# A change to a kernel

A Trainium2 kernel in Tile. Each change is traced through the code before it is run; then its result is given, and at the end why.

## The inputs

From the reference program:

~~~python
D_MODEL = 1024
BATCH = 1
SEQ = 1024
DEPTH = 1
MEM_LEN = 256
N_MLSTM_HEADS = 4
MLSTM_HEAD_DIM = 128
MLSTM_WIDTH = N_MLSTM_HEADS * MLSTM_HEAD_DIM
CONV_WIDTH = 4
MLSTM_CHUNK = 128
N_DIFF_HEADS = 4
DIFF_QK_DIM = 64
DIFF_V_DIM = 2 * DIFF_QK_DIM
DIFF_WIDTH = N_DIFF_HEADS * DIFF_V_DIM
Q_BLOCK = 128
N_MEM_HEADS = 4
MEM_HEAD_DIM = 128
MEM_WIDTH = N_MEM_HEADS * MEM_HEAD_DIM
MIX_WIDTH = MLSTM_WIDTH + DIFF_WIDTH + MEM_WIDTH
IN_WIDTHS = (MLSTM_WIDTH, MLSTM_WIDTH, MLSTM_WIDTH,
             2 * N_DIFF_HEADS * DIFF_QK_DIM, 2 * N_DIFF_HEADS * DIFF_QK_DIM, DIFF_WIDTH, DIFF_WIDTH,
             MEM_WIDTH, MEM_WIDTH)
IN_WIDTH = 4608
NORM_EPS = 1e-6
kernel_name = 'hybrid_mlstm_diffattn_memxattn'
_first_inputs = setup_inputs
_narrow_inputs = setup_inputs
~~~

The reference program's inputs, by name, type and shape:

~~~text
x: float32 [1, 1024, 1024]
mem: float32 [1, 256, 1024]
norm_g: float32 [1, 1024]
w_in: float32 [1, 1024, 4608]
conv_w: float32 [1, 4, 512]
conv_b: float32 [1, 512]
wq_m: float32 [1, 4, 128, 128]
wk_m: float32 [1, 4, 128, 128]
wv_m: float32 [1, 4, 128, 128]
w_if: float32 [1, 1536, 8]
b_if: float32 [1, 8]
mnorm_g: float32 [1, 512]
skip_m: float32 [1, 512]
lam_q1: float32 [1, 64]
lam_k1: float32 [1, 64]
lam_q2: float32 [1, 64]
lam_k2: float32 [1, 64]
dnorm_g: float32 [1, 512]
mem_norm_g: float32 [1, 1024]
w_mem_kv: float32 [1, 1024, 1024]
w_out: float32 [1, 1536, 1024]
final_g: float32 [1024]
~~~

## The kernel

This version passes the check below. Parts that the changes do not touch are left out, as marked.

~~~python
from contextlib import ExitStack
import concourse.bass as bass
import concourse.tile as tile
from concourse import mybir
from concourse.masks import make_identity
from concourse._compat import with_exitstack
F32 = mybir.dt.float32
F32R = mybir.dt.float32r
BF16 = mybir.dt.bfloat16
AF = mybir.ActivationFunctionType
ALU = mybir.AluOpType
AX = mybir.AxisListType
P = 128
S = 1024
D = 1024
NB = 8
H = 4
EPS = 1e-6
NEG = -1.0e30
LAM_INIT = 0.2
CS = float(P) ** -0.5
POOL_LO = ("wkm0", "wkm1")
BUFS = {"h": 16, "w": 8, "g": 5, "qk": 14, "vd": 4, "p": 4, "pT": 2}
WIDE = ("qk",)
C_XM, C_OM, C_ZM, C_QD, C_KD, C_VD, C_ZD, C_QC, C_ZC = [512 * i for i in range(9)]
@with_exitstack
def hybrid_layer(ctx: ExitStack, tc: tile.TileContext, x, mem, norm_g, w_in, conv_w, conv_b, wq_m, wk_m,
                 wv_m, w_if, b_if, mnorm_g, skip_m, lam_q1, lam_k1, lam_q2, lam_k2, dnorm_g, mem_norm_g,
                 w_mem_kv, w_out, final_g, out):
    nc = tc.nc
    act, dve, pool, pe = nc.scalar, nc.vector, nc.gpsimd, nc.tensor
    load = nc.sync.dma_start
    store = nc.sync.dma_start
    x, mem, w_in, w_mem_kv, w_out, out = x[0], mem[0], w_in[0], w_mem_kv[0], w_out[0], out[0]
    cst = ctx.enter_context(tc.tile_pool(name="cst", bufs=1))
    sm = ctx.enter_context(tc.tile_pool(name="sm", bufs=3))
    ps = ctx.enter_context(tc.tile_pool(name="ps", bufs=2, space=bass.MemoryType.PSUM))
    dr = ctx.enter_context(tc.tile_pool(name="dr", bufs=1, space=bass.MemoryType.DRAM))
    big = ctx.enter_context(tc.tile_pool(name="big", bufs=1))
    def slot(tag, name, dt=F32, n=1024):
        tile_ = big.tile([P, max(n, 1032) if tag in WIDE else n], dt, tag=tag, bufs=BUFS[tag], name=name)
        return tile_[:, :n] if tag in WIDE else tile_
    def half(name):
        return slot("g", name, n=512)
    def pj(name):
        return ps.tile([P, 512], F32, tag="pj", name=name)
    def po(name):
        return ps.tile([P, 512], F32, tag="o", name=name)
    def pbig(name):
        return ps.tile([P, 1024], F32, tag="s", name=name)
    act.preload_act_table_set("natural_log_exp_and_others")
    ident = cst.tile([P, P], F32, name="ident")
    make_identity(nc, ident)
    identb = cst.tile([P, P], BF16, name="identb")
    dve.tensor_copy(out=identb, in_=ident)
    maskb = cst.tile([P, P], BF16, name="maskb")
    dve.memset(maskb, 0.0)
    pool.affine_select(out=maskb, in_=maskb, pattern=[[-1, P]], compare_op=ALU.is_ge, fill=NEG, base=0,
                       channel_multiplier=1)
    mhalf = cst.tile([P, 8], F32, name="mhalf")
    dve.memset(mhalf, -0.5)
    def rsqrt_mean(dst, ssq, n, width, tag):
        t = sm.tile([P, 8], F32, tag="rs", name=f"rs_{tag}")
        dve.tensor_scalar(out=t[:, :width], in0=ssq, scalar1=1.0 / n, scalar2=EPS, op0=ALU.mult, op1=ALU.add)
        pool.tensor_tensor(out=dst, in0=t[:, :width], in1=mhalf[:, :width], op=ALU.pow)
    def split(dst_hi, dst_lo, src):
        act.activation(dst_hi, src, AF.Copy)
        dve.tensor_tensor(out=dst_lo, in0=src, in1=dst_hi.bitcast(F32), op=ALU.subtract)
    def split_w(hi, lo, raw, lo_eng=None):
        pool.tensor_scalar(out=hi, in0=raw, scalar1=1.0, scalar2=0.0, op0=ALU.mult, op1=ALU.add)
        (lo_eng or dve).tensor_tensor(out=lo, in0=raw, in1=hi.bitcast(F32), op=ALU.subtract)
    def sigmoid(dst, src, tmp):
        act.activation(tmp, src, AF.Exp, scale=-1.0)
        act.activation(tmp, tmp, AF.Ln, bias=1.0)
        act.activation(dst, tmp, AF.Exp, scale=-1.0)
    stream, raws = [], {}
    def plan_w(src, c0, tag, wide=False, wtag="w", rtag="w"):
        v = src.rearrange("(k p) c -> p k c", p=P)
        for g in range(2 if wide else 1):
            ap = v[:, 4 * g:4 * g + 4, c0:c0 + 256] if wide else v[:, :, c0:c0 + P]
            stream.append((f"{tag}{g}" if wide else tag, ap, 4 if wide else 8, wtag, rtag))
    for h in range(H):
        plan_w(w_mem_kv, h * P, f"wkm{h}")
    for cg in range(2):
        plan_w(w_mem_kv, 512 + 256 * cg, f"wvm{cg}", True, "qk")
    for h in range(H):
        plan_w(w_in, C_QC + h * P, f"wqc{h}")
        plan_w(w_in, C_ZC + h * P, f"wzc{h}")
    for h in range(H):
        plan_w(w_in, C_XM + h * P, f"wxm{h}")
    for cg in range(2):
        plan_w(w_in, C_OM + 256 * cg, f"wom{cg}", True)
    for h in range(H):
        plan_w(w_in, C_ZM + h * P, f"wzm{h}")
    for cg in range(2):
        plan_w(w_in, C_VD + 256 * cg, f"wvd{cg}", True)
    for n_, h in (("q", 0), ("k", 0), ("q", 1), ("k", 1), ("z", 0), ("q", 2), ("k", 2), ("z", 1), ("q", 3), ("k", 3), ("z", 2),
                  ("z", 3)):
        plan_w(w_in, {"q": C_QD, "k": C_KD, "z": C_ZD}[n_] + h * P, f"w{n_}d{h}")
    def fetch_w(n):
        while len(raws) < min(n, len(stream)):
            tag, ap, kk, _, rtag = stream[len(raws)]
            raw = raws[tag] = slot(rtag, f"{tag}r")
            load(out=raw.rearrange("p (k c) -> p k c", k=kk), in_=ap)
    def load_w(tag):
        i = [e[0] for e in stream].index(tag)
        fetch_w(i + 1 + {"wzc0": 1, "wqc1": 1, "wzc1": 0}.get(tag, 2))
        kk, wtag = stream[i][2:4]
        hi, lo = [slot(wtag, f"{tag}{part}", F32R) for part in range(2)]
        split_w(hi, lo, raws[tag], pool if tag in POOL_LO else None)
        return [v.rearrange("p (k c) -> p k c", k=kk) for v in (hi, lo)]
    def load_w256(tag):
        return [load_w(f"{tag}{g}") for g in range(2)]
    def hT_ap(t, k, part, c0, n):
        return hT[t, k // 2, part][:, k % 2, c0:c0 + n]
    def proj_T_steps(w, t, tag):
        acc = pj(tag)
        n = 0
        for k in range(8):
            for wp, hp in ((0, 0), (0, 1), (1, 0)):
                pe.matmul(acc, lhsT=w[wp][:, k, :], rhs=hT_ap(t, k, hp, 0, 512), start=n == 0, stop=n == 23)
                n += 1
                yield
        return acc
    def run(steps):
        while True:
            try:
                next(steps)
            except StopIteration as e:
                return e.value
    def proj_T(w, t, tag):
        return run(proj_T_steps(w, t, tag))
    def proj_N(w2, b, tag):
        acc = pj(tag)[:, :256]
        n = 0
        for k in range(8):
            for hp, wp in ((0, 0), (0, 1), (1, 0)):
                pe.matmul(acc, lhsT=hT_ap(b // 4, k, hp, (b % 4) * P, P), rhs=w2[k // 4][wp][:, k % 4, :],
                          start=n == 0, stop=n == 23)
                n += 1
        return acc
    Y = dr.tile([NB, P, 12, P], F32, name="Yd")
    def store_y(kt, t, ap):
        store(out=Y[4 * t:4 * t + 4, :, kt, :].rearrange("b p s -> p b s"),
              in_=ap.rearrange("p (b s) -> p b s", b=4))
    def norm_transpose(src, blocks, g_, tag, sink):
        gbc, gsrc = g_
        for b in blocks:
            xt = slot("p", f"{tag}x{b}")
            load(out=xt, in_=src[b * P:(b + 1) * P, :])
            if b == 0 and gsrc is not None:
                load(out=gbc, in_=gsrc[0].partition_broadcast(P))
            xn = slot("pT", f"{tag}n{b}")
            ssq = sm.tile([P, 1], F32, tag="ssq", name=f"{tag}ssq{b}")
            act.activation(xn, xt, AF.Square, accum_out=ssq)
            rstd = sm.tile([P, 1], F32, tag="rstd", name=f"{tag}rstd{b}")
            rsqrt_mean(rstd, ssq, D, 1, f"{tag}{b}")
            dve.scalar_tensor_tensor(out=xn, in0=xt, scalar=rstd, in1=gbc, op0=ALU.mult, op1=ALU.mult)
            pt = pbig(f"{tag}pt{b}")
            for k in range(8):
                pe.transpose(out=pt[:, k * P:(k + 1) * P], in_=xn[:, k * P:(k + 1) * P], identity=ident)
            for k0, kk, dhi, dlo in sink(b):
                split(dhi, dlo, pt[:, k0 * P:(k0 + kk) * P].rearrange("p (k t) -> p k t", k=kk))
    mT = [[slot("vd", f"mT{g}{part}", F32R).rearrange("p (k m) -> p k m", k=4) for part in range(2)]
          for g in range(2)]
    hT = {}
    for t in range(2):
        for kp in range(4):
            for part in range(2):
                hT[t, kp, part] = slot("h", f"hT{t}{kp}{part}", F32R).rearrange("p (k t) -> p k t", k=2)
    def m_sink(b):
        return [[4 * g, 4] + [mT[g][part][:, :, b * P:(b + 1) * P] for part in range(2)] for g in range(2)]
    def x_sink(b):
        c = slice((b % 4) * P, (b % 4 + 1) * P)
        return [[2 * kp, 2] + [hT[b // 4, kp, part][:, :, c] for part in range(2)] for kp in range(4)]
    mgbc = slot("qk", "mgbc")
    gbc = slot("qk", "gbc")
    norm_transpose(mem, range(2), (mgbc, mem_norm_g), "m", m_sink)
    kmh = slot("qk", "kmh", F32R).rearrange("p (h m) -> p h m", h=H)
    kml = slot("qk", "kml", F32R).rearrange("p (h m) -> p h m", h=H)
    vm = slot("qk", "vm").rearrange("p (b c) -> p b c", b=2)
    def km_head(h):
        w = load_w(f"wkm{h}")
        acc = pj(f"km{h}")[:, :256]
        n = 0
        for k in range(8):
            for wp, mp_ in ((0, 0), (0, 1), (1, 0)):
                pe.matmul(acc, lhsT=w[wp][:, k, :], rhs=mT[k // 4][mp_][:, k % 4, :], start=n == 0, stop=n == 23)
                n += 1
        split(kmh[:, h, :], kml[:, h, :], acc)
    def vm_cols(cg):
        w2 = load_w256(f"wvm{cg}")
        for b in range(2):
            acc = pj(f"vm{cg}{b}")[:, :256]
            n = 0
            for k in range(8):
                for mp_, wp in ((0, 0), (0, 1), (1, 0)):
                    pe.matmul(acc, lhsT=mT[k // 4][mp_][:, k % 4, b * P:(b + 1) * P],
                              rhs=w2[k // 4][wp][:, k % 4, :], start=n == 0, stop=n == 23)
                    n += 1
            act.activation(vm[:, b, cg * 256:(cg + 1) * 256], acc, AF.Copy)
    wcomb = cst.tile([P, 64], F32, name="wcomb")
    wqk = []
    def gate_weights():
        wif = half("wif")[:, :96].rearrange("p (g c) -> p g c", g=12)
        load(out=wif, in_=w_if[0].rearrange("(g p) c -> p g c", p=P))
        wsrc, wt = slot("p", "wsrc"), slot("pT", "wt")
        pc = po("wcp")
        both = slot("qk", "wqk", F32R)
        wqk.extend(both[:, i * 512:i * 512 + 512].rearrange("p (h e) -> p h e", h=H) for i in range(2))
        for g, src in enumerate((wq_m, wk_m, wv_m)):
            half_ = slice((g % 2) * 512, (g % 2) * 512 + 512)
            raw, wT = wsrc[:, half_], wt[:, half_]
            load(out=raw.rearrange("p (h e) -> p h e", h=H), in_=src[0].rearrange("h d e -> d h e"))
            pt = po(f"wtp{g}")
            for h in range(H):
                pe.transpose(out=pt[:, h * P:(h + 1) * P], in_=raw[:, h * P:(h + 1) * P], identity=ident)
            act.activation(wT, pt, AF.Copy)
            if g == 1:
                for h in range(H):
                    for i in range(2):
                        pe.matmul(pc[:, h * 8:h * 8 + 8], lhsT=wt[:, i * 512 + h * P:i * 512 + (h + 1) * P],
                                  rhs=wif[:, 4 * i + h, :], start=i == 0, stop=i == 1)
                pq = po("wqkp")
                for h in range(H):
                    pe.matmul(pq[:, h * P:(h + 1) * P], lhsT=wt[:, h * P:(h + 1) * P],
                              rhs=wt[:, 512 + h * P:512 + (h + 1) * P], start=True, stop=True)
                act.activation(raw, pq, AF.Copy, scale=CS)
                split(both[:, :512], both[:, 512:], raw)
        for h in range(H):
            pe.matmul(pc[:, 32 + h * 8:40 + h * 8], lhsT=wt[:, h * P:(h + 1) * P], rhs=wif[:, 8 + h, :], start=True,
                      stop=True)
        dve.tensor_copy(out=wcomb, in_=pc[:, :64])
    qc, szc = {}, {}
    wc_ = {}
    def cross_weights(h):
        qc[h] = slot("qk", f"qch{h}", F32R), slot("qk", f"qcl{h}", F32R)
        szc[h] = slot("qk", f"szc{h}", n=1032)[:, :1024]
        wc_[h] = load_w(f"wqc{h}"), load_w(f"wzc{h}")
    def cross_proj(h, t):
        (qh, ql), sz = qc[h], szc[h]
        c = slice(t * 512, t * 512 + 512)
        split(qh[:, c], ql[:, c], proj_T(wc_[h][0], t, f"qc{h}{t}"))
        acc = proj_T(wc_[h][1], t, f"zc{h}{t}")
        sigmoid(sz[:, c], acc, sz[:, c])
        dve.tensor_tensor(out=sz[:, c], in0=acc, in1=sz[:, c], op=ALU.mult)
    def cross_core(h, t):
        (qh, ql), sz = qc[h], szc[h]
        sc = pbig(f"sc{h}{t}").rearrange("p (b m) -> p b m", b=4)
        for b in range(4):
            tok = slice((4 * t + b) * P, (4 * t + b + 1) * P)
            for n, (a_, b_) in enumerate(((qh, kmh), (qh, kml), (ql, kmh))):
                pe.matmul(sc[:, b, :], lhsT=a_[:, tok], rhs=b_[:, h, :], start=n == 0, stop=n == 2)
        nb = sm.tile([P, 4], F32, tag="cnb", name=f"cnb{h}{t}")
        dve.tensor_reduce(out=nb, in_=sc, op=ALU.max, axis=AX.X)
        dve.tensor_scalar(out=nb, in0=nb, scalar1=-CS, scalar2=None, op0=ALU.mult)
        pr = slot("p", f"cp{h}{t}").rearrange("p (b m) -> p b m", b=4)
        sums = sm.tile([P, 4], F32, tag="csum", name=f"csum{h}{t}")
        for b in range(4):
            act.activation(pr[:, b, :], sc[:, b, :], AF.Exp, scale=CS, bias=nb[:, b:b + 1],
                           accum_out=sums[:, b:b + 1])
        dve.reciprocal(out=sums, in_=sums)
        for b in range(4):
            pool.tensor_scalar(out=pr[:, b, :], in0=pr[:, b, :], scalar1=sums[:, b:b + 1], scalar2=0.0,
                               op0=ALU.mult, op1=ALU.add)
        pT = [slot(t_, f"cpT{t_}{h}{t}", F32R).rearrange("p (m s) -> p m s", m=2) for t_ in ("p", "pT")]
        for m in range(2):
            pt = po(f"cpt{h}{t}{m}")
            for b in range(4):
                pe.transpose(out=pt[:, b * P:(b + 1) * P], in_=pr[:, b, m * P:(m + 1) * P], identity=ident)
            split(pT[0][:, m, :], pT[1][:, m, :], pt)
        acc = po(f"oc{h}{t}")
        for m in range(2):
            for n, (a_, b_) in enumerate(((vmh, 0), (vml, 0), (vmh, 1))):
                pe.matmul(acc, lhsT=a_[:, m, h * P:(h + 1) * P], rhs=pT[b_][:, m, :], start=m == 0 and n == 0,
                          stop=m == 1 and n == 2)
        c = slice(t * 512, t * 512 + 512)
        dve.tensor_tensor(out=sz[:, c], in0=acc, in1=sz[:, c], op=ALU.mult)
        store_y(4 + h, t, sz[:, c])
    def x_block(b):
        norm_transpose(x, (b,), (gbc, norm_g if b == 0 else None), "x", x_sink)
    km_head(0)
    km_head(1)
    x_block(0)
    km_head(2)
    x_block(1)
    km_head(3)
    x_block(2)
    vm_cols(0)
    x_block(3)
    vm_cols(1)
    cross_weights(0)
    x_block(4)
    cross_proj(0, 0)
    x_block(5)
    cross_weights(1)
    x_block(6)
    cross_proj(1, 0)
    x_block(7)
    vmh = slot("qk", "vmh", F32R).rearrange("p (b c) -> p b c", b=2)
    vml = slot("qk", "vml", F32R).rearrange("p (b c) -> p b c", b=2)
    split_w(vmh, vml, vm, pool)
    mn = cst.tile([P, H], F32, name="mn")
    sk = cst.tile([P, H], F32, name="sk")
    cb = cst.tile([P, H], F32, name="cb")
    cw = cst.tile([P, 4, H], F32, name="cw")
    bif = cst.tile([P, 8], F32, name="bif")
    load(out=mn, in_=mnorm_g[0].rearrange("(h p) -> p h", p=P))
    load(out=sk, in_=skip_m[0].rearrange("(h p) -> p h", p=P))
    load(out=cb, in_=conv_b[0].rearrange("(h p) -> p h", p=P))
    for k in range(4):
        load(out=cw[:, k, :], in_=conv_w[0][k].rearrange("(h p) -> p h", p=P))
    load(out=bif, in_=b_if[0].partition_broadcast(P))
    dnc = cst.tile([P, H], F32, name="dnc")
    load(out=dnc, in_=dnorm_g[0].rearrange("(h p) -> p h", p=P))
    dve.tensor_scalar(out=dnc, in0=dnc, scalar1=1.0 - LAM_INIT, scalar2=None, op0=ALU.mult)
    lamt = slot("p", "lamt")
    lamv = lamt[:, :256].rearrange("p (i e) -> p i e", i=4)
    for i, v in enumerate((lam_q1, lam_k1, lam_q2, lam_k2)):
        load(out=lamv[:, i, :], in_=v[0].partition_broadcast(P))
    nlam = cst.tile([P, 1], F32, name="nlam")
    lt = lamt[:, 256:384].rearrange("p (i e) -> p i e", i=2)
    ls = cst.tile([P, 2], F32, name="ls")
    for i in range(2):
        dve.tensor_tensor(out=lt[:, i, :], in0=lamv[:, 2 * i, :], in1=lamv[:, 2 * i + 1, :], op=ALU.mult)
    dve.tensor_reduce(out=ls, in_=lt, op=ALU.add, axis=AX.X)
    act.activation(ls, ls, AF.Exp)
    dve.tensor_tensor(out=nlam, in0=ls[:, 1:2], in1=ls[:, 0:1], op=ALU.subtract)
    dve.tensor_scalar(out=nlam, in0=nlam, scalar1=LAM_INIT, scalar2=None, op0=ALU.subtract)
    gate_weights()
    cross_proj(0, 1)
    cross_proj(1, 1)
    for h in range(H):
        if h > 1:
            cross_weights(h)
            for t in range(2):
                cross_proj(h, t)
        for t in range(2):
            cross_core(h, t)
    lo64, hi64 = slice(0, 64), slice(64, 128)
    QA, KA, KB, od_, ssq_, zg = {}, {}, {}, {}, {}, {}
    wd_ = {}
    def diff_w(tag):
        if tag not in wd_:
            wd_[tag] = load_w(tag)
        return wd_[tag]
    DW = ["wqd0", "wkd0", "wqd1", "wkd1", "wzd0", "wqd2", "wkd2", "wzd1", "wqd3", "wkd3", "wzd2", "wzd3"]
    def diff_w2(tag):
        w = diff_w(tag)
        i = DW.index(tag) + 1
        if i < len(DW):
            diff_w(DW[i])
        return w
    def proj_steps(h):
        w = diff_w2(f"wqd{h}")
        q = QA[h] = [slot("qk", f"QA{h}{m}", F32R) for m in range(2)]
        for t in range(2):
            c = slice(t * 512, t * 512 + 512)
            acc = yield from proj_T_steps(w, t, f"qd{h}{t}")
            for m, src, oth in ((0, lo64, hi64), (1, hi64, lo64)):
                act.activation(q[m][src, c], acc[src], AF.Copy, scale=0.125)
                dve.scalar_tensor_tensor(out=q[m][oth, c], in0=acc[src], scalar=0.125, in1=q[m][src, c].bitcast(F32),
                                         op0=ALU.mult, op1=ALU.subtract)
        w = diff_w2(f"wkd{h}")
        ka = KA[h] = [slot("qk", f"KA{h}{m}", F32R) for m in range(2)]
        kb = KB[h] = [slot("qk", f"KB{h}{m}", F32R) for m in range(2)]
        for t in range(2):
            c = slice(t * 512, t * 512 + 512)
            acc = yield from proj_T_steps(w, t, f"kd{h}{t}")
            for m, src, oth in ((0, lo64, hi64), (1, hi64, lo64)):
                for dst in (src, oth):
                    act.activation(ka[m][dst, c], acc[src], AF.Copy)
                for dst in (src, oth):
                    dve.tensor_tensor(out=kb[m][dst, c], in0=acc[src], in1=ka[m][src, c].bitcast(F32),
                                      op=ALU.subtract)
    def z_steps(h):
        w = diff_w2(f"wzd{h}")
        for t in (1, 0):
            acc = yield from proj_T_steps(w, t, f"zd{h}{t}")
            sg = zg[h, t] = half(f"szd{h}{t}")
            sigmoid(sg, acc, sg)
            dve.scalar_tensor_tensor(out=sg, in0=acc, scalar=dnc[:, h:h + 1], in1=sg, op0=ALU.mult, op1=ALU.mult)
    bk = {}
    def scores(h, j, m):
        if h not in od_:
            od_[h] = slot("qk", f"od{h}", n=1032)[:, :1024].rearrange("p (b c) -> p b c", b=NB)
            ssq_[h] = sm.tile([P, NB], F32, tag="dssq", name=f"dssq{h}")
        n = (j + 1) * P
        if m == 0:
            bk[h, j] = [sm.tile([P, 2], F32, tag=tg, name=f"{tg}{h}{j}") for tg in ("dnb", "dsum")] + [[]]
        nb, sums, pp = bk[h, j][:3]
        sc = pbig(f"ds{h}{j}{m}")
        lhs = QA[h][m][:, j * P:(j + 1) * P]
        for c0 in range(0, n, 512):
            w_ = min(512, n - c0)
            last = c0 + w_ == n
            pe.matmul(sc[:, c0:c0 + w_], lhsT=lhs, rhs=KA[h][m][:, c0:c0 + w_], start=True, stop=False)
            pe.matmul(sc[:, c0:c0 + w_], lhsT=lhs, rhs=KB[h][m][:, c0:c0 + w_], start=False, stop=not last)
            if last:
                pe.matmul(sc[:, n - P:n], lhsT=identb, rhs=maskb, start=False, stop=True)
        dve.tensor_reduce(out=nb[:, m:m + 1], in_=sc[:, :n], op=ALU.max, axis=AX.X, negate=True)
        p_ = slot("p", f"dp{h}{j}{m}")
        act.activation(p_[:, :n], sc[:, :n], AF.Exp, bias=nb[:, m:m + 1], accum_out=sums[:, m:m + 1])
        pp.append(p_)
        if m:
            rec = sm.tile([P, 3], F32, tag="drec", name=f"drec{h}{j}")
            bk[h, j].append(rec)
            dve.reciprocal(out=rec[:, :2], in_=sums)
            dve.scalar_tensor_tensor(out=rec[:, 2:3], in0=rec[:, 1:2], scalar=nlam, in1=sums[:, 0:1], op0=ALU.mult,
# ... lines 410 to 412 left out
    def turn(h, j):
        pp = bk[h, j][2]
        pT = slot("pT", f"dpT{h}{j}")
        bk[h, j].append(pT)
        for g in range(0, j + 1, 4):
            cnt = min(4, j + 1 - g)
            pt = po(f"dpt{h}{j}{g}")
            for i in range(cnt):
                pe.transpose(out=pt[:, i * P:(i + 1) * P], in_=pp[0][:, (g + i) * P:(g + i + 1) * P], identity=ident)
            if g:
                dve.tensor_copy(out=pT[:, g * P:(g + cnt) * P], in_=pt[:, :cnt * P])
            else:
                act.activation(pT[:, g * P:(g + cnt) * P], pt[:, :cnt * P], AF.Copy)
    def values(h, j):
        rec, pT = bk[h, j][3:]
        od, ssq = od_[h], ssq_[h]
        acc = po(f"dov{h}{j}")[:, :P]
        for i in range(j + 1):
            pe.matmul(acc, lhsT=pT[:, i * P:(i + 1) * P], rhs=vd[h][:, i, :], start=i == 0, stop=i == j)
        dve.tensor_scalar(out=od[:, j, :], in0=acc, scalar1=rec[:, 0:1], scalar2=None, op0=ALU.mult)
        sq = sm.tile([P, P], F32, tag="dsq", name=f"dsq{h}{j}", bufs=2)
        act.activation(sq, acc, AF.Square, scale=rec[:, 0:1], accum_out=ssq[:, j:j + 1])
    def diff_norm(h, ts):
        od = od_[h]
        b0, b1 = 4 * ts[0], 4 * ts[-1] + 4
        rstd = sm.tile([P, NB], F32, tag="drstd", name=f"drstd{h}{b0}")
        rsqrt_mean(rstd[:, b0:b1], ssq_[h][:, b0:b1], P, b1 - b0, f"d{h}{b0}")
        for j in range(b0, b1):
            pool.tensor_scalar(out=od[:, j, :], in0=od[:, j, :], scalar1=rstd[:, j:j + 1], scalar2=0.0,
                               op0=ALU.mult, op1=ALU.add)
    def diff_out(h, ts):
        for t in ts:
            sg = zg[h, t]
            pt = po(f"dot{h}{t}")
            for i in range(4):
                pe.transpose(out=pt[:, i * P:(i + 1) * P], in_=od_[h][:, 4 * t + i, :], identity=ident)
            dve.tensor_tensor(out=sg, in0=pt, in1=sg, op=ALU.mult)
            store_y(8 + h, t, sg)
    def vd_block(cg, b, w2):
        acc = proj_N(w2, b, f"vd{cg}{b}")
        act.activation(vd[2 * cg][:, b, :], acc[:, :P], AF.Copy)
        dve.tensor_copy(out=vd[2 * cg + 1][:, b, :], in_=acc[:, P:])
    SOd = [dr.tile([P, 512], F32, name=f"SOd{b}") for b in range(NB)]
    def om_cols(cg):
        w2 = load_w256(f"wom{cg}")
        for b in range(NB):
            acc = proj_N(w2, b, f"om{cg}{b}")
            so = half(f"so{cg}{b}")[:, :256]
            sigmoid(so, acc, so)
            store(out=SOd[b][:, cg * 256:(cg + 1) * 256], in_=so)
    xm, xcv = [], []
    for h in range(H):
        xm.append(slot("qk" if h < 3 else "vd", f"xm{h}"))
        xcv.append(slot("qk" if h < 3 else "vd", f"xcv{h}"))
    wkm, wvm = slot("qk", "wkm"), slot("qk", "wvm")
    wkc = wkm[:, :544].rearrange("p (h e) -> p h e", h=H)
    wvc = wvm[:, :544].rearrange("p (h e) -> p h e", h=H)
    SG = half("SG").rearrange("p (b k c) -> p b k c", b=NB, k=8)
    def mlstm_weights():
        pool.tensor_scalar(out=wkc[:, :, :P], in0=ident.unsqueeze(1).broadcast_to([P, H, P]), scalar1=1.0, scalar2=0.0,
                           op0=ALU.mult, op1=ALU.add)
        load(out=wvc[:, :, :P], in_=wv_m[0].rearrange("h d e -> d h e"))
        for i, dst in enumerate((wkc, wvc)):
            pool.tensor_scalar(out=dst[:, :, P:], in0=wcomb[:, 32 * i:32 * i + 32].rearrange("p (h c) -> p h c", h=H),
                               scalar1=1.0, scalar2=0.0, op0=ALU.mult, op1=ALU.add)
    QKd = dr.tile([NB, P, 2, H, P], F32, name="QKd")
    KVd = dr.tile([NB, P, 1032], F32, name="KVd")
    SZd = [dr.tile([4, P, 512], F32, name=f"SZd{t}") for t in range(2)]
    def xm_proj(h):
        w = load_w(f"wxm{h}")
        for t in range(2):
            act.activation(xm[h][:, t * 512:(t + 1) * 512], proj_T(w, t, f"xm{h}{t}"), AF.Copy)
        xc = xcv[h]
        act.activation(xc, xm[h], AF.Identity, scale=cw[:, 3, h:h + 1], bias=cb[:, h:h + 1])
        for k in range(3):
            d = 3 - k
            dve.scalar_tensor_tensor(out=xc[:, d:], in0=xm[h][:, :S - d], scalar=cw[:, k, h:h + 1], in1=xc[:, d:],
                                     op0=ALU.mult, op1=ALU.add)
        sg = slot("p", f"xsg{h}")
        sigmoid(sg, xc, sg)
        dve.tensor_tensor(out=xc, in0=xc, in1=sg, op=ALU.mult)
    def qk_head(h):
        xh, xl = slot("qk", f"xh{h}", F32R), slot("qk", f"xl{h}", F32R)
        split(xh, xl, xcv[h])
        store(out=QKd[:, :, 1, h, :].rearrange("b p s -> p b s"), in_=xcv[h].rearrange("p (b s) -> p b s", b=NB))
        tmp = slot("qk", f"qkt{h}")
        for t in range(2):
            c = slice(t * 512, t * 512 + 512)
            acc = po(f"qk{h}{t}")
            for n, (a_, b_) in enumerate(((0, xh), (0, xl), (1, xh))):
                pe.matmul(acc, lhsT=wqk[a_][:, h, :], rhs=b_[:, c], start=n == 0, stop=n == 2)
            act.activation(tmp[:, c], acc, AF.Copy)
        store(out=QKd[:, :, 0, h, :].rearrange("b p s -> p b s"), in_=tmp.rearrange("p (b s) -> p b s", b=NB))
    def kv_block(b):
# ... lines 507 to 510 left out
        sgv = SG[:, b].rearrange("p (s g h) c -> p s g h c", s=2, g=2)
        pk = [po(f"ka{b}{g}")[:, :272].rearrange("p (h c) -> p h c", h=2) for g in range(2)]
        pv = pbig(f"vb{b}")
        for h in range(H):
            pe.matmul(pk[h // 2][:, h % 2, :], lhsT=xcv[h][:, tok], rhs=wkc[:, h, :], start=True, stop=True)
        for h in range(H):
            o = (h // 2) * 512 + (h % 2) * 136
            pe.matmul(pv[:, o:o + 136], lhsT=xm[h][:, tok], rhs=wvc[:, h, :], start=True, stop=True)
        vb = pv.rearrange("p (g r) -> p g r", g=2)[:, :, :272].rearrange("p g (h c) -> p g h c", h=2)
        for g in range(2):
            act.activation(kv[:, g * 256:(g + 1) * 256].rearrange("p (h c) -> p h c", h=2), pk[g][:, :, :P], AF.Copy)
            dve.tensor_copy(out=sgv[:, 0, g], in_=pk[g][:, :, P:])
        dve.tensor_copy(out=v4, in_=vb[:, :, :, :P])
        dve.tensor_copy(out=sgv[:, 1], in_=vb[:, :, :, P:])
        store(out=KVd[b], in_=kv)
    RBd = dr.tile([NB, 2, H, P], F32, name="RBd")
    DCd = dr.tile([H, NB], F32, name="DCd")
    dec = cst.tile([P, H, NB], F32, name="dec")
    colA = cst.tile([P, NB, H], F32, name="colA")
    colW = cst.tile([P, NB, H], F32, name="colW")
    colE = cst.tile([P, NB, H], F32, name="colE")
    def gates():
        G = cst.tile([P, NB, 8], F32, name="G")
        dve.tensor_reduce(out=G, in_=SG.rearrange("p b k c -> p b c k"), op=ALU.add, axis=AX.X)
        dve.tensor_tensor(out=G, in0=G, in1=bif.unsqueeze(1).broadcast_to([P, NB, 8]), op=ALU.add)
        LF = cst.tile([P, NB, H], F32, name="LF")
        L2 = cst.tile([P, NB, H], F32, name="L2")
        act.activation(L2, G[:, :, 4:], AF.Abs)
        act.activation(L2, L2, AF.Exp, scale=-1.0)
        act.activation(L2, L2, AF.Ln, bias=1.0)
        dve.tensor_scalar(out=LF, in0=G[:, :, 4:], scalar1=0.0, scalar2=None, op0=ALU.min)
        dve.tensor_tensor(out=LF, in0=LF, in1=L2, op=ALU.subtract)
        pf, pi = pbig("pf"), pbig("pi")
        for b in range(NB):
            pe.transpose(out=pf[0:H, b * P:(b + 1) * P], in_=LF[:, b, :], identity=ident)
        for b in range(NB):
            pe.transpose(out=pi[0:H, b * P:(b + 1) * P], in_=G[:, b, 0:H], identity=ident)
        rb, rA = slot("vd", "rb"), slot("vd", "rA")
        rM, rd = slot("p", "rM"), slot("p", "rd")
        rneg, rint = slot("p", "rneg"), slot("p", "rint")
        cs_ = slot("pT", "cs")
        rows = lambda a: a[0:H]
        chk = lambda a: a[0:H].rearrange("p (b s) -> p b s", b=NB)
# ... lines 554 to 558 left out
        dve.tensor_tensor(out=rows(rA), in0=pi[0:H], in1=rows(rb), op=ALU.subtract)
        act.activation(chk(rneg)[:, 1:, 0], chk(rb)[:, :NB - 1, P - 1], AF.Copy)
        dve.tensor_tensor_scan(out=rows(rM), data0=rows(rneg), data1=rows(rA), initial=0.0, op0=ALU.add, op1=ALU.max)
        mp = cst.tile([H, NB], F32, name="mp")
        pool.memset(mp, 0.0)
        dve.tensor_tensor(out=mp[:, 1:], in0=chk(rb)[:, :NB - 1, P - 1], in1=chk(rM)[:, :NB - 1, P - 1], op=ALU.add)
        dve.tensor_tensor(out=chk(rint), in0=mp.unsqueeze(2).broadcast_to([H, NB, P]), in1=chk(rM), op=ALU.subtract)
        act.activation(rows(rint), rows(rint), AF.Exp)
        act.activation(rows(rd), rows(rM), AF.Copy, scale=-1.0)
        for g, row in enumerate((rd, rint)):
            store(out=RBd[:, g].rearrange("b h s -> h b s"), in_=chk(row))
        decr = cst.tile([H, NB], F32, name="decr")
        dve.tensor_copy(out=decr, in_=chk(rint)[:, :, P - 1])
        store(out=DCd, in_=decr)
        load(out=dec, in_=DCd.partition_broadcast(P))
        act.activation(cs_[0:H], rows(rA), AF.Copy)
        dve.tensor_tensor(out=cs_[32:32 + H].rearrange("p (b s) -> p b s", b=NB), in0=chk(rA),
                          in1=chk(rM)[:, :, P - 1:P].broadcast_to([H, NB, P]), op=ALU.subtract)
        dve.tensor_tensor(out=cs_[64:64 + H], in0=rows(rb), in1=rows(rM), op=ALU.add)
        pcol = pbig("pcol")
        for b in range(NB):
            pe.transpose(out=pcol[:, b * P:b * P + 96], in_=cs_[0:96, b * P:(b + 1) * P], identity=ident[0:96, 0:96])
        pcv = pcol.rearrange("p (b s) -> p b s", b=NB)
        dve.tensor_copy(out=colA, in_=pcv[:, :, 0:H])
# ... lines 583 to 595 left out
    def zm_head(h):
        w = load_w(f"wzm{h}")
        for t in range(2):
            acc = proj_T(w, t, f"zm{h}{t}")
            sg = half(f"szm{h}{t}")
            sigmoid(sg, acc, sg)
            dve.tensor_tensor(out=sg, in0=acc, in1=sg, op=ALU.mult)
            store(out=SZd[t][:, :, h * P:(h + 1) * P].rearrange("b p s -> p b s"),
                  in_=sg.rearrange("p (b s) -> p b s", b=4))
    hs = lambda a, h, o=0, n=P, st=P: a[:, o + h * st:o + h * st + n]
    ymr_ = {}
    ct_ = {-1: None}
    uu, cl_, so_ = {}, {}, {}
    def chunk_load(c):
        kv = slot("qk", f"kvc{c}", n=1032)
        load(out=kv, in_=KVd[c])
        t1 = slot("qk", f"t1{c}")
        load(out=t1, in_=QKd[c].rearrange("p g h s -> p (g h s)"))
        rbc = slot("qk", f"rbc{c}")
        load(out=rbc, in_=RBd[c].rearrange("g h s -> (g h s)").partition_broadcast(P))
        cl_[c] = kv, t1, rbc
    def out_load(c):
        soz = so_[c] = slot("qk", f"soz{c}")
        load(out=soz[:, :512], in_=SOd[c])
        load(out=soz[:, 512:], in_=SZd[c // 4][c % 4])
    wv_ = {}
    def chunk_a(c):
        kv, t1, rbc = cl_[c]
        wv_[c] = slot("qk", f"wc{c}", n=1032)
        pS = po(f"pS{c}")
        for h in range(H):
            pe.matmul(hs(pS, h), lhsT=hs(t1, h, 512), rhs=hs(t1, h), start=True, stop=True)
        for h in range(H):
            dve.tensor_scalar(out=hs(rbc, h), in0=hs(rbc, h), scalar1=colA[:, c, h:h + 1], scalar2=None, op0=ALU.add)
        pool.affine_select(out=rbc[:, :512].rearrange("p (h s) -> p h s", h=H),
                           in_=rbc[:, :512].rearrange("p (h s) -> p h s", h=H), pattern=[[0, H], [1, P]],
# ... lines 632 to 636 left out
        for h in range(H):
            pool.tensor_scalar(out=wav[:, h, :], in0=hs(kv, h, 512, 129, 130), scalar1=colW[:, c, h:h + 1],
                               scalar2=0.0, op0=ALU.mult, op1=ALU.add)
            pool.tensor_scalar(out=hs(t1, h, 512), in0=hs(t1, h, 512), scalar1=sk[:, h:h + 1], scalar2=0.0, op0=ALU.mult,
                               op1=ALU.add)
    def chunk_b(c):
# ... lines 643 to 664 left out
        r = sm.tile([P, 2, 2], F32, tag="mr", name=f"mr{c}")
# ... lines 666 to 673 left out
    def chunk_out(c):
# ... lines 675 to 678 left out
        mv = sm.tile([P, H, 2], F32, tag="mv", name=f"mv{c}")
        st = sm.tile([P, H, 6], F32, tag="bst", name=f"bst{c}")
# ... lines 681 to 684 left out
        rst = sm.tile([P, H], F32, tag="mrs", name=f"mrs{c}")
# ... lines 686 to 690 left out
        pt = po(f"mt{c}")
# ... lines 692 to 699 left out
    KORD = (4, 5, 0, 1, 2, 3)
    CORD = (4, 5, 6, 7, 0, 1, 2, 3)
    WO = [(kp, nh) for kp in KORD for nh in range(2)]
    def fetch_wo(n):
        wov = w_out.rearrange("(k p) c -> p k c", p=P)
        while len(wor_) < min(n, len(WO)):
            kp, nh = WO[len(wor_)]
            raw = wor_[kp, nh] = slot("vd" if len(wor_) % 5 < 3 else "qk", f"wor{kp}{nh}")
            load(out=raw.rearrange("p (k c) -> p k c", k=2),
                 in_=wov[:, 2 * kp:2 * kp + 2, nh * 512:(nh + 1) * 512])
    def split_wo(kps):
        for kp in kps:
            for nh in range(2):
                i = WO.index((kp, nh))
                fetch_wo(i + 5)
                hi, lo = wo[kp, nh] = [slot("w" if kp > 3 else "h", f"wo{kp}{nh}{part}", F32R) for part in range(2)]
                raw = wor_[kp, nh]
                if i < 6 and i % 2 == 0:
                    pool.tensor_scalar(out=hi, in0=raw, scalar1=1.0, scalar2=0.0, op0=ALU.mult, op1=ALU.add)
                else:
                    act.activation(hi, raw, AF.Copy)
                (pool if i < 6 else dve).tensor_tensor(out=lo, in0=raw, in1=hi.bitcast(F32), op=ALU.subtract)
    yp_, yd_, xr_, accs_ = {}, {}, {}, {}
    def y_load(c, rtag="p"):
        yr = slot(rtag, f"yr{c}")
        load(out=yr, in_=Y[c, :, 0:8, :].rearrange("p k s -> p (k s)"))
        yh, yl = yp_[c] = slot("qk", f"yh{c}", F32R), slot("qk", f"yl{c}", F32R)
        split(yh, yl, yr)
    def yd_load(c):
        yr = slot("p", f"ydr{c}")[:, :512]
        load(out=yr, in_=Y[c, :, 8:12, :].rearrange("p k s -> p (k s)"))
        yd = yd_[c] = slot("pT", f"yd{c}", F32R)
        split(yd[:, :512], yd[:, 512:], yr)
        xr = xr_[c] = slot("qk", f"xr{c}")
        load(out=xr, in_=x[c * P:(c + 1) * P, :])
    def product_steps(c, nh, kps, c0=0, n_=512, acc=None):
        if c == CORD[1] and (c, 0) not in accs_:
            two = pbig(f"op{c}")
# ... lines 738 to 741 left out
        for kp in kps:
# ... lines 743 to 752 left out
    def products(*a):
        run(product_steps(*a))
    def out_block(c, kps=KORD):
        xr = xr_[c]
        fs = sm.tile([P, 2], F32, tag="fssq", name=f"fssq{c}")
        fr = sm.tile([P, 1], F32, tag="rstd", name=f"frstd{c}")
        if c == CORD[-1]:
            xg = slot("qk", f"xg{c}")
            fs3 = sm.tile([P, 4], F32, tag="fssq3", name="fssq3", bufs=1)
# ... lines 762 to 811 left out
    ctx.enter_context(tc.manual_schedule(engines={mybir.EngineType.PE}))
    MM = 0.232
# ... lines 814 to 816 left out
    def fill(n):
        while n > 0 and todo:
            try:
                next(todo[0])
                n -= 1
            except StopIteration:
                todo.pop(0)
        return n
    def step(blk, n):
# ... lines 826 to 838 left out
        pend["V"], pend["T"] = pend["T"], blk
    def stage(blocks, n_mm, after=None):
        span = n_mm * MM + sum(block_us(j) for _, j in blocks)
        done, used = 0.0, 0
        for i, (h, j) in enumerate(blocks):
            want = max(0, round(((i + 1) * span / len(blocks) - done - block_us(j)) / MM))
            want = min(want, n_mm - used)
            step((h, j), want)
            used += want
            done += want * MM + block_us(j)
            if after:
                after(i)
    def tail(h):
        def f(i):
            if i == 1 and h:
                diff_norm(h - 1, (0, 1))
            if i == 3 and h:
                diff_out(h - 1, (0, 1))
        return f
    JS = (0, 7, 1, 6, 2, 5, 3, 4)
# ... lines 859 to 890 left out
    load(out=fg, in_=final_g.partition_broadcast(P))
# ... lines 892 to 898 left out
_INS = ['x', 'mem', 'norm_g', 'w_in', 'conv_w', 'conv_b', 'wq_m', 'wk_m', 'wv_m', 'w_if', 'b_if', 'mnorm_g', 'skip_m',
        'lam_q1', 'lam_k1', 'lam_q2', 'lam_k2', 'dnorm_g', 'mem_norm_g', 'w_mem_kv', 'w_out', 'final_g']
_OUTS = [((1, 1024, 1024), 'float32')]
def kernel(**inputs):
# ... lines 903 to 909 left out
    for name in _INS:
        a = _np.ascontiguousarray(inputs[name])
        arrays[f"in_{name}_dram"] = a
        args.append(nc.dram_tensor(f"in_{name}_dram", a.shape, _mybir.dt.from_np(a.dtype), kind="ExternalInput").ap())
    for i, (shape, dtype) in enumerate(_OUTS):
        dt = _mybir.dt.from_np(_np.dtype(dtype))
        args.append(nc.dram_tensor(f"out_{i}_dram", shape, dt, kind="ExternalOutput").ap())
# ... lines 917 to 922 left out
~~~

## The check

Each version is built for the chip and then run in the instruction-level simulator with its race detector on. The run must end, and the outputs must be finite and agree with the reference within bounds. A version can fail by a data race, a semaphore race, a deadlock, NaN or inf, wrong values, a read of memory that it has not written, or a refusal by the build. The simulator fills memory that was never written with NaN and refuses most reads of bytes that still belong to an earlier tile. Tile gives a tile its slot at its first write; tiles of one tag take their slots in the order in which the code first writes them, while other ready work may be reordered; a deadlock over slots is found when the kernel is built.

## Change 1, to the kernel above

~~~diff
--- before.py
+++ after.py
@@ -80,9 +80,9 @@
             ap = v[:, 4 * g:4 * g + 4, c0:c0 + 256] if wide else v[:, :, c0:c0 + P]
             stream.append((f"{tag}{g}" if wide else tag, ap, 4 if wide else 8, wtag, rtag))
     for h in range(H):
-        plan_w(w_mem_kv, h * P, f"wkm{h}")
+        plan_w(w_mem_kv, h * P, f"wkm{h}", rtag="h")
     for cg in range(2):
-        plan_w(w_mem_kv, 512 + 256 * cg, f"wvm{cg}", True, "qk")
+        plan_w(w_mem_kv, 512 + 256 * cg, f"wvm{cg}", True, "qk", "h")
     for h in range(H):
         plan_w(w_in, C_QC + h * P, f"wqc{h}")
         plan_w(w_in, C_ZC + h * P, f"wzc{h}")
@@ -143,31 +143,29 @@
     def store_y(kt, t, ap):
         store(out=Y[4 * t:4 * t + 4, :, kt, :].rearrange("b p s -> p b s"),
               in_=ap.rearrange("p (b s) -> p b s", b=4))
-    def norm_transpose(src, blocks, g_, tag, sink):
-        gbc, gsrc = g_
-        for b in blocks:
-            xt = slot("p", f"{tag}x{b}")
-            load(out=xt, in_=src[b * P:(b + 1) * P, :])
-            if b == 0 and gsrc is not None:
-                load(out=gbc, in_=gsrc[0].partition_broadcast(P))
-            xn = slot("pT", f"{tag}n{b}")
-            ssq = sm.tile([P, 1], F32, tag="ssq", name=f"{tag}ssq{b}")
-            act.activation(xn, xt, AF.Square, accum_out=ssq)
-            rstd = sm.tile([P, 1], F32, tag="rstd", name=f"{tag}rstd{b}")
-            rsqrt_mean(rstd, ssq, D, 1, f"{tag}{b}")
-            dve.scalar_tensor_tensor(out=xn, in0=xt, scalar=rstd, in1=gbc, op0=ALU.mult, op1=ALU.mult)
-            pt = pbig(f"{tag}pt{b}")
-            for k in range(8):
-                pe.transpose(out=pt[:, k * P:(k + 1) * P], in_=xn[:, k * P:(k + 1) * P], identity=ident)
-            for k0, kk, dhi, dlo in sink(b):
-                split(dhi, dlo, pt[:, k0 * P:(k0 + kk) * P].rearrange("p (k t) -> p k t", k=kk))
+    def norm_load(src, b, tag):
+        xt = slot("p", f"{tag}x{b}")
+        load(out=xt, in_=src[b * P:(b + 1) * P, :])
+        return xt
+    def norm_mul(xt, b, gbc, tag):
+        xn = slot("pT", f"{tag}n{b}")
+        ssq = sm.tile([P, 1], F32, tag="ssq", name=f"{tag}ssq{b}")
+        act.activation(xn, xt, AF.Square, accum_out=ssq)
+        rstd = sm.tile([P, 1], F32, tag="rstd", name=f"{tag}rstd{b}")
+        rsqrt_mean(rstd, ssq, D, 1, f"{tag}{b}")
+        dve.scalar_tensor_tensor(out=xn, in0=xt, scalar=rstd, in1=gbc, op0=ALU.mult, op1=ALU.mult)
+        return xn
+    def norm_turn(xn, b, tag, sink, pt=None):
+        pt = pbig(f"{tag}pt{b}") if pt is None else pt
+        for k in range(8):
+            pe.transpose(out=pt[:, k * P:(k + 1) * P], in_=xn[:, k * P:(k + 1) * P], identity=ident)
+        for k0, kk, dhi, dlo in sink(b):
+            split(dhi, dlo, pt[:, k0 * P:(k0 + kk) * P].rearrange("p (k t) -> p k t", k=kk))
+    def busy(pt, n):
+        for _ in range(n):
+            pe.matmul(pt[:, :512], lhsT=identb, rhs=identb.unsqueeze(1).broadcast_to([P, 4, P]), start=True, stop=True)
     mT = [[slot("vd", f"mT{g}{part}", F32R).rearrange("p (k m) -> p k m", k=4) for part in range(2)]
           for g in range(2)]
-    hT = {}
-    for t in range(2):
-        for kp in range(4):
-            for part in range(2):
-                hT[t, kp, part] = slot("h", f"hT{t}{kp}{part}", F32R).rearrange("p (k t) -> p k t", k=2)
     def m_sink(b):
         return [[4 * g, 4] + [mT[g][part][:, :, b * P:(b + 1) * P] for part in range(2)] for g in range(2)]
     def x_sink(b):
@@ -175,7 +173,28 @@
         return [[2 * kp, 2] + [hT[b // 4, kp, part][:, :, c] for part in range(2)] for kp in range(4)]
     mgbc = slot("qk", "mgbc")
     gbc = slot("qk", "gbc")
-    norm_transpose(mem, range(2), (mgbc, mem_norm_g), "m", m_sink)
+    xt_ = {}
+    order = ExitStack()
+    order.enter_context(tc.manual_schedule(engines={mybir.EngineType.PE}))
+    mx = [norm_load(mem, 0, "m")]
+    load(out=mgbc, in_=mem_norm_g[0].partition_broadcast(P))
+    mx.append(norm_load(mem, 1, "m"))
+    grow, ones = slot("h", "grow")[0:1], half("ones")[0:1, :P]
+    nc.scalar.dma_start(out=grow, in_=norm_g)
+    dve.memset(ones, 1.0)
+    fetch_w(2)
+    xt_[0] = norm_load(x, 0, "x")
+    fetch_w(4)
+    xt_[1] = norm_load(x, 1, "x")
+    fetch_w(8)
+    mp_ = pbig("mpt0")
+    busy(mp_, 16)
+    norm_turn(norm_mul(mx[0], 0, mgbc, "m"), 0, "m", m_sink, mp_)
+    gp = [pj(f"gp{i}") for i in range(2)]
+    for i in range(2):
+        pe.matmul(gp[i], lhsT=ones, rhs=grow[:, i * 512:(i + 1) * 512], start=True, stop=True)
+        act.activation(gbc[:, i * 512:(i + 1) * 512], gp[i], AF.Copy)
+    norm_turn(norm_mul(mx[1], 1, mgbc, "m"), 1, "m", m_sink)
     kmh = slot("qk", "kmh", F32R).rearrange("p (h m) -> p h m", h=H)
     kml = slot("qk", "kml", F32R).rearrange("p (h m) -> p h m", h=H)
     vm = slot("qk", "vm").rearrange("p (b c) -> p b c", b=2)
@@ -277,8 +296,15 @@
         c = slice(t * 512, t * 512 + 512)
         dve.tensor_tensor(out=sz[:, c], in0=acc, in1=sz[:, c], op=ALU.mult)
         store_y(4 + h, t, sz[:, c])
+    hT = {}
+    for t in range(2):
+        for kp in range(4):
+            for part in range(2):
+                hT[t, kp, part] = slot("h", f"hT{t}{kp}{part}", F32R).rearrange("p (k t) -> p k t", k=2)
     def x_block(b):
-        norm_transpose(x, (b,), (gbc, norm_g if b == 0 else None), "x", x_sink)
+        if b not in xt_:
+            xt_[b] = norm_load(x, b, "x")
+        norm_turn(norm_mul(xt_[b], b, gbc, "x"), b, "x", x_sink)
     km_head(0)
     km_head(1)
     x_block(0)
@@ -297,22 +323,20 @@
     x_block(6)
     cross_proj(1, 0)
     x_block(7)
+    order.close()
     vmh = slot("qk", "vmh", F32R).rearrange("p (b c) -> p b c", b=2)
     vml = slot("qk", "vml", F32R).rearrange("p (b c) -> p b c", b=2)
     split_w(vmh, vml, vm, pool)
-    mn = cst.tile([P, H], F32, name="mn")
-    sk = cst.tile([P, H], F32, name="sk")
-    cb = cst.tile([P, H], F32, name="cb")
-    cw = cst.tile([P, 4, H], F32, name="cw")
+    vrow = half("vrow")[0:32, :P]
+    for i, v in enumerate((mnorm_g[0], skip_m[0], conv_b[0], *(conv_w[0][k] for k in range(4)), dnorm_g[0])):
+        load(out=vrow[4 * i:4 * i + 4, :], in_=v.rearrange("(h p) -> h p", p=P))
+    pv_ = po("vcols")
+    pe.transpose(out=pv_[:, :32], in_=vrow, identity=ident[0:32, 0:32])
+    vcol = cst.tile([P, 8, H], F32, name="vcol")
+    dve.tensor_copy(out=vcol, in_=pv_[:, :32].rearrange("p (i h) -> p i h", i=8))
+    mn, sk, cb, cw, dnc = vcol[:, 0], vcol[:, 1], vcol[:, 2], vcol[:, 3:7], vcol[:, 7]
     bif = cst.tile([P, 8], F32, name="bif")
-    load(out=mn, in_=mnorm_g[0].rearrange("(h p) -> p h", p=P))
-    load(out=sk, in_=skip_m[0].rearrange("(h p) -> p h", p=P))
-    load(out=cb, in_=conv_b[0].rearrange("(h p) -> p h", p=P))
-    for k in range(4):
-        load(out=cw[:, k, :], in_=conv_w[0][k].rearrange("(h p) -> p h", p=P))
     load(out=bif, in_=b_if[0].partition_broadcast(P))
-    dnc = cst.tile([P, H], F32, name="dnc")
-    load(out=dnc, in_=dnorm_g[0].rearrange("(h p) -> p h", p=P))
     dve.tensor_scalar(out=dnc, in0=dnc, scalar1=1.0 - LAM_INIT, scalar2=None, op0=ALU.mult)
     lamt = slot("p", "lamt")
     lamv = lamt[:, :256].rearrange("p (i e) -> p i e", i=4)
~~~

### Trace

1. The hunks, in the diff's order.
 - `plan_w`: raw tiles of `wkm0..3` and `wvm00,01,10,11` move from tag "w" (8 slots) to tag "h" (16 slots).
 - `norm_transpose` is cut into `norm_load`, `norm_mul` and `norm_turn`; `busy` adds bf16 matmuls; creation of `hT` moves down.
 - The prologue opens `tc.manual_schedule(engines={PE})` as `order`, loads ahead (tag "p"), fetches 8 raws, adds `grow` ("h") and `ones` ("g"), and forms `gbc` by a K=1 matmul into two "pj" tiles.
 - `x_block` uses preloaded `xt_`.
 - `order.close()` comes after `x_block(7)`. Small vectors arrive as 32 rows in `vrow`, are transposed into `po("vcols")`, then copied to `vcol`.

2. Tag "h". Does it run out? `grow` plus eight raws is 9. `x_block(0)` first writes the eight `hT[0,..]`, making 17, so one release is needed. `grow` is last read by the `gp` matmuls and `wkm0r` by its split, both earlier. `x_block(4)` writes eight more, 25 in total, needing 9 releases: `grow`, four `wkm` and four `wvm` raws. The last is read in `vm_cols(1)`, which precedes `x_block(4)`. Closed by that order.

3. Tag "p" (4 slots): `mx0`, `mx1`, `xx0`, `xx1` fill it. `xx2` takes the slot of `mx0`, whose readers are in `norm_mul(mx[0], ...)`. Tag "pT" (2) holds one `xn` per block, released by its transposes. Both are satisfied in code order.

4. Who writes `gbc`? `pe.matmul(gp[i], lhsT=ones, rhs=grow[:, ...])` reads partition 0 of both operands, K=1, written by `nc.scalar.dma_start(out=grow, in_=norm_g)` and `dve.memset(ones, 1.0)`. The output is [128,512] fp32, one bank. Two ScalarE copies fill all 1024 columns before `norm_mul` of block x0. Tile orders them through the tile accesses.

5. `busy(mp_, 16)`: lhsT is `identb` [128,128] and rhs a broadcast [128,4,128] of bf16, output 512 fp32 columns, one bank. It writes bank 0 of `mpt0`, and the transposes overwrite those columns afterwards. The Trainium skill's PSUM page says TensorE writes land in issue order. Both the `busy` matmuls and the transposes use all 128 rows, so no row-tile pair arises. No stale sum remains, since the transposes do not accumulate onto them (`start` semantics of a transpose into its own columns).

6. `vrow[0:32]`: i runs 0..7, rows 4i..4i+3: i=0 rows 0-3, i=3 rows 12-15, i=7 rows 28-31. All 32 partitions and 128 columns are written before the transpose. The output [128,32] has column 4i+h; `vcol` is "p i h". `cw = vcol[:, 3:7]` gives `cw[:, k, h:h+1]` with k=0..3 from i=3..6. `dnc` is i=7. The names match their sources.

7. Tag "w" with the PE order. The raws of `wqc*` and `wzc*` still use "w". `load_w("wvm10")` (i=6) fetches 9: `wqc0r`. `load_w("wvm11")` fetches 10: `wzc0r`. `load_w("wqc0")` (i=8) fetches 11: `wqc1r`, then hi and lo. `load_w("wzc0")` (i=9) fetches 11, then hi and lo. The `wkm` pairs are released by the `km_head` matmuls, so they do not hold slots. After `cross_weights(0)` the live tiles are `wqc0` hi/lo, `wzc0` hi/lo and `wqc1r`: 5.

8. `cross_weights(1)`: `load_w("wqc1")` (i=10) fetches 12, adding `wzc1r` (6), then hi and lo (8). After the split `wqc1r` is released (7). `load_w("wzc1")` fetches 12, nothing new; hi makes 8. The lo tile is written by `tensor_tensor(out=lo, in0=raw, in1=hi...)`, which needs `wzc1r` and hi alive: a ninth tile against `"w": 8`. Each tile is 8·128 = 1024 columns, one slot.

9. Which release can supply the ninth slot? `wqc0` and `wzc0` are still read by `cross_proj(0, 1)`, which stands after `gate_weights()`. `wqc1` is read by `cross_proj(1, 0)` and `cross_proj(1, 1)`. `wzc1r` and hi are inputs of the very write. So only `cross_proj(0, 1)` or the completion of `cross_proj(1, 1)` frees a slot.

10. How does the passing code resolve a count of 9 against 8? Its PE work is not under `manual_schedule` until much later. "pj" tiles must be first written in code order: `qc10`, `zc10`, `qc01`. The first matmul of `zc10` is (wp, hp) = (0, 0), which needs only hi, so `zc10` gets its slot. `qc10` is evacuated and `qc01` takes the other. `x_block(7)` and then the `qc01` matmuls may be scheduled ahead of the third `zc10` matmul, (1, 0). When `qc01` ends, `wqc0` hi/lo are released and lo gets its slot. The count is therefore met by PE reordering.

11. Does the new code still allow that reordering? From the prologue through `x_block(7)` all PE instructions stand under `manual_schedule` for PE, taken as holding them in code order; the later pacing by `fill`/`step` rests on the same meaning. Code order is `cross_weights(1)`, `x_block(6)`, `cross_proj(1, 0)`, `x_block(7)`, `order.close()`. The third matmul of `zc10` reads `w[1][:, 0, :]`, the lo tile. It waits for lo.

12. Following the chain: lo waits for a "w" slot; the slot waits for `cross_proj(0, 1)`; its matmuls read `hT_ap(1, k, hp, 0, 512)`, all 512 columns, including columns 384..511 written by the split of `x_block(7)`; that split waits for the PE transposes of `x_block(7)`; those stand behind `zc10` in the PE order. The `zc10` matmul waits for lo. The cycle is closed, whatever happens after `order.close()`, because the transposes lie before it. `cross_proj(1, 1)` also needs `hT[1]`, so it gives no way out.

13. Could the "h" move relieve "w"? It takes away only the `wkm`/`wvm` raws, all dead by step 8. Nothing in the 9 live tiles changes tag. The suspicion stands.

14. Other accesses traced close. The left-out parts (`chunk_*`, `gates`, `out_block` and others) do not bear on this point. The one assumption is that `manual_schedule` keeps PE in code order. Under it the cycle exists on every schedule, and slot deadlocks are found at build, before any value is computed. Forecast: deadlock over the "w" slots at `wzc1` lo.

Verdict before the run: it deadlocks (chance of passing: 13 in 100).

### Result

The version deadlocked.

~~~text
DeadlockException: Deadlock detected!
Tile wzc11_691 (needed by I-693, InstTensorTensor from kernel.py::71) is waiting for a slot of tag 'w' of pool 'big' (bufs=8); all of that tag's slots are held by wqc00_563, wqc01_564, wqc10_686, wqc11_687, wzc00_567, wzc01_568, wzc10_690, wzc1r_684.
If the tiles on a line above must be live at the same time, raise bufs= for their tag or give some of them another tag.
  line 941, in kernel: with _tile.TileContext(nc, schedule_with_timeline_sim=True) as tc:
~~~

## Trying a fix

Step 12 found this cycle. `wzc11_691` is `wzc1` lo, refused by `bufs=8`; the eight holders are both `wqc0`, `wzc0` and `wqc1` pairs, `wzc10_690` and `wzc1r_684`. The repair must put the last readers of `wqc0` and `wzc0` before `zc10` in PE order.

~~~diff
--- before.py
+++ after.py
@@ -322,6 +322,7 @@
     cross_weights(1)
     x_block(6)
+    x_block(7)
+    cross_proj(0, 1)
     cross_proj(1, 0)
-    x_block(7)
     order.close()
     vmh = slot("qk", "vmh", F32R).rearrange("p (b c) -> p b c", b=2)
@@ -353,5 +354,4 @@
     dve.tensor_scalar(out=nlam, in0=nlam, scalar1=LAM_INIT, scalar2=None, op0=ALU.subtract)
     gate_weights()
-    cross_proj(0, 1)
     cross_proj(1, 1)
     for h in range(H):
~~~

With `x_block(7)` and `cross_proj(0, 1)` ahead, the `wqc0` and `wzc0` pairs are released without `wzc1` lo; four slots come free before `zc10` needs it. The "pj" order becomes `qc01`, `zc01`, `qc10`, `zc10`. At `cross_proj(1, 0)` tag "qk" holds `kmh`, `kml`, `vm` and six head tiles, nine of 14; `gbc` was last read for `x_block(7)`. The remaining risk is a fault past the old deadlock, in the `vrow` path or unprinted lines. Chance of passing: 84 in 100.

The patched version passed the check.

The pass confirms the cycle, which the patch removes at the build; the patched version was not run on a chip. "The repair must put the last readers of `wqc0` and `wzc0` before `zc10`" asks too much: the `qc01` matmuls alone release the `wqc0` pair, and one slot is enough. The patch gives up `cross_proj(1, 0)` as PE work before `x_block(7)`. Closing `order` before `cross_proj(1, 0)` is another place.

## Why change 1 failed

A tile may wait for a slot only if the release it needs does not depend on work that stands, in a fixed order of one engine, behind that tile's own reader. The rule follows from Tile: a slot is given at the first write, after a holder's last access. Before the change PE was not held in code order here, so `x_block(7)` and part of `cross_proj(0, 1)` could likely run ahead.

On a chip. The build stops while the instructions are being ordered, so no program exists and nothing reaches a chip.

The trace in hindsight. The forecast was right, and by the real cause: step 8 counted the ninth tile and step 12 closed the cycle. The stream indices, fetch counts and live sets of steps 7 and 8 hold when recounted. Step 9 names the wrong point in `cross_proj(1, 1)`: the `qc11` matmuls alone release the `wqc1` pair, and its completion could not come first, because `zc11` reads `wzc1` lo. The cycle is unchanged, since `qc11` also needs `hT[1]`.

Step 11 took it as given that `manual_schedule` holds PE in code order; the deadlock, and the pass after a reordering of calls alone, agree with it. Step 10, on how the passing kernel escapes, is an inference that its pass supports without showing the schedule. The failing run computed no values, so it did not test steps 4 to 6; the patched version keeps those lines and passes.

To carry over. When a change fixes an engine's issue order over code that used to be reordered, count the live tiles of each tag at every new first write in that order. Check that the release a full tag waits for does not depend on work of the same engine placed behind the consumer of the waiting tile.
